# A change to a kernel

A Trainium2 kernel in raw Bass. Each change is traced through the code before it is run; then its result is given, and at the end why.

## The inputs

From the reference program:

~~~python
D_MODEL = 1024
BATCH = 1
SEQ = 256
DEPTH = 2
CHUNK = 64
Q_BLOCK = 128
EPS = 1e-6
HEAD_DIM = 64
FOX_HEADS = 8
FOX_W = FOX_HEADS * HEAD_DIM
SB_HEADS = 8
SB_W = SB_HEADS * HEAD_DIM
MLA_HEADS = 8
MLA_Q_RANK = 384
MLA_KV_RANK = 256
MLA_NOPE = 64
MLA_ROPE = 32
MLA_V = 64
MLA_W = MLA_HEADS * MLA_V
ROPE_BASE = 10000.0
N_BRANCH = 3
D_FF = -(-8 * D_MODEL // (3 * 256)) * 256
SPLIT_WIDTHS = (3 * FOX_W, FOX_HEADS, MLA_Q_RANK, MLA_KV_RANK, MLA_ROPE, 3 * SB_W, N_BRANCH * D_MODEL)
IN_WIDTH = int(sum(SPLIT_WIDTHS))
SPLIT_POINTS = [int(p) for p in np.cumsum(SPLIT_WIDTHS)[:-1]]
GRID_W = 64
CTX_LEN = 256
NEG_INF = -1e30
NA_HEADS = 8
NA_HEAD_DIM = 64
NA_WIDTH = NA_HEADS * NA_HEAD_DIM
NA_KH = 8
NA_KW = 16
SGU_GROUPS = 8
SGU_WIDTH = D_MODEL - NA_WIDTH
SGU_GROUP_DIM = SGU_WIDTH // SGU_GROUPS
SGU_CHUNK = 128
HYB_IN = 3 * NA_WIDTH + 2 * SGU_WIDTH
RET_HEADS = 8
RET_QK_DIM = D_MODEL // RET_HEADS
RET_V_DIM = 2 * RET_QK_DIM
RET_CHUNK = 128
D_FF_2 = 2816
def setup_inputs(seed=0):
    out = dict(first_inputs(seed))
    for name, value in second_inputs(seed + 1).items():
        if name != "x":
            out[name + "_2"] = value
    return out
def setup_inputs(seed=0):
    import zlib
    import numpy as np
    out = dict(_drawn_inputs(seed))
    spreads = {}
    factors = {'b_ada': 3.357,
     'g_mla_q': 8.0,
     'g_mla_kv': 4.997,
     'na_rpb_2': 27.712,
     'ffn_conv_b_2': 5.203,
     'sgu_b_2': 2.843}
    for name, (base, spread) in spreads.items():
        noise = np.random.default_rng([zlib.crc32(name.encode()), seed]).standard_normal(out[name].shape)
        drawn = base * np.exp(spread * noise) if base else spread * noise
        out[name] = __import__('jax').numpy.asarray(drawn.astype(out[name].dtype))
    for name, factor in factors.items():
        out[name] = (out[name] * factor).astype(out[name].dtype)
    return out
~~~

## The kernel

This version passes the check below. Parts that the changes do not touch are left out, as marked.

~~~python
from contextlib import ExitStack
import numpy as np
import concourse.bass as bass
from concourse import mybir
F32 = mybir.dt.float32
F32R = mybir.dt.float32r
BF16 = mybir.dt.bfloat16
I32 = mybir.dt.int32
ACT = mybir.ActivationFunctionType
ALU = mybir.AluOpType
AX = mybir.AxisListType
P = 128
T = 256
D = 1024
KD = D // P
DEPTH = 2
H = 8
DH = 64
W = H * DH
# ... lines 20 to 27 left out
N_ADA = 6 * KD
N_COND = 3
ADA_EARLY = 2 * KD
# ... lines 31 to 34 left out
TILES_PER_PANEL = 8
PANEL = TILES_PER_PANEL * TILE
RING = 7
# ... lines 38 to 43 stand in the diff
PANELS_1 = -(-TILES_1 // TILES_PER_PANEL)
assert PANELS_1 % RING == 0
PAR1 = {}
for _name, _n in (("b_ada", N_ADA), ("g_mix", KD), ("g_ffn", KD), ("g_q", KQ), ("g_kv", KKV), ("b_fox", 1)):
# ... lines 48 to 57 left out
for _name, _n in (("b_ada", N_ADA), ("norm_g", 4 * KD), ("conv_w", CONV * 2 * FT), ("conv_b", 2 * FT)):
# ... lines 59 to 66 left out
PANELS_2 = [t // TILES_PER_PANEL for t in TILES_2]
assert all(t % TILES_PER_PANEL == 0 for t in (TILES_1, *TILES_2))
# ... lines 69 to 91 left out
def retention_constants():
    key = np.arange(T2).reshape(4, P).T[:, :, None]
    q = np.arange(T)[None, None, :]
    ahead = np.where(key < T, q - key, q - key + T2)
    behind = np.where(key < T, key - q, key - q)
    dist = np.stack([np.maximum(ahead, 0), np.maximum(behind, 0)], 1).reshape(P, 8, T)
    mask = np.stack([ahead >= 0, behind >= 0], 1)[:, :, 0:2, :].reshape(P, 4, T)
# ... lines 99 to 118 left out
def panels(tiles):
    t = np.concatenate(tiles)
    pad = -len(t) % TILES_PER_PANEL
    if pad:
        t = np.concatenate([t, np.zeros((pad, P, P), np.float32)])
    return t.reshape(-1, TILES_PER_PANEL, P, P).transpose(0, 2, 1, 3).reshape(-1, P, PANEL)
def tape_block1(i, l):
# ... lines 126 to 144 left out
    gate = stationary(sec[6])
    ends = [0, H + 3, 2 * H + 3, STEPS]
    for b, n in enumerate(("w_o_fox", "w_o_mla", "w_o_sb")):
        out += [gate[ends[b] * KD:ends[b + 1] * KD], stationary(i[n][l])]
    out += [stationary(i["w_out"][l])]
# ... lines 150 to 154 left out
def tape_block2(i, j):
    out = []
    if j == 0:
        q, k, v, su, sg = np.split(i["hyb_w_in_2"][0], 5, axis=1)
        out += [streaming(sg), stationary(q), stationary(k), stationary(su), streaming(v), stationary(i["hyb_w_out_2"][0])]
    else:
        w = i["ret_w_in_2"][0]
        q, k, v, g = np.split(w, [D, 2 * D, 2 * D + H * RV], axis=1)
        out += [stationary(q), stationary(k), streaming(v), stationary(g), stationary(i["ret_w_out_2"][0])]
    w, w_out = stationary(i["ffn_w_in_2"][j]), i["ffn_w_out_2"][j]
    for c, (first, last) in enumerate(parts_of(j)):
        for f in made_before(j, c):
            out += [w[f * KD:(f + 1) * KD], w[(FT + f) * KD:(FT + f + 1) * KD]]
        out += [stationary(w_out[first * P:last * P])]
# ... lines 169 to 184 left out
class Signal:
    def __init__(self, sem, per_layer):
        self.sem, self.per_layer = sem, per_layer
    def __call__(self, n, layer=0):
        assert 0 <= n < 2 * self.per_layer
        return self.sem, layer * self.per_layer + n + 1
def branch_at(i):
    b, rest = divmod(i - H - 2, H)
# ... lines 193 to 242 left out
def two_blocks(nc, tape, ada_first_in, adas, consts, par1, cond_in, pos_in, x_in, par2_in, misc_in, ctx_in, bias_in,
               sgu_w_in, sgu_b_in, axial, dist_in, mask_in, out):
    n_panels = tape.shape[0]
# ... lines 246 to 251 left out
    with ExitStack() as ctx:
        def sb(name, *shape, dt=F32):
            return ctx.enter_context(nc.sbuf_tensor(name, [P, *shape], dt))
        def semaphore(name):
# ... lines 256 to 258 left out
        with nc.sbuf_tensor("ring", [P, RING, PANEL], F32) as ring:
            pass
        ring_l = sb("ring_l", RING, PANEL, dt=F32R)
        ring_r = sb("ring_r", RING, PANEL, dt=F32R)
        x = sb("x", KD, T2)
        cst = sb("cst", n_const)
        par1_all = sb("par1_all", DEPTH, N_PAR1)
        par = sb("par", N_PAR1)
# ... lines 267 to 278 left out
        with nc.sbuf_tensor("work", [P, WORK + (ADA_SLOTS + N_COND) * D], F32) as work:
# ... lines 280 to 324 left out
        cond = at(ada_at, N_COND, D)
# ... lines 326 to 334 left out
        sb_qk, sb_v = carve(2 * WT, T), carve(2, W)
# ... lines 336 to 369 left out
        na_qk = carve(2 * WT, T2)
# ... lines 371 to 404 left out
        ret_g = u2[:, :, T:T2]
# ... lines 406 to 414 left out
        landed = [semaphore(f"panel_landed{s}") for s in range(RING)]
        rounded = semaphore("panel_rounded")
        rounded_first = semaphore("panel_rounded_first")
        parted = semaphore("panel_parted")
        panel_used = semaphore("panel_used")
        ada_landed = [semaphore(f"ada_landed{s}") for s in range(ADA_SLOTS)]
        loaded = {n: semaphore(f"loaded_{n}") for n in ("cst", "par1", "cond", *(f"ada{q}" for q in range(ADA_FIRST_PARTS)),
# ... lines 422 to 427 left out
        ADA_LATE = N_ADA - ADA_EARLY
# ... lines 429 to 481 left out
        for n, branch in enumerate(("fox", "sb", "mla")):
# ... lines 483 to 494 left out
        for f in range(KD):
# ... lines 496 to 498 left out
            FREED[f"w_out{f}"], FREED[f"down{f}"] = (x_mixed, f), (x_ready, KD + f)
        for f in range(FT):
            FREED[f"ffn_gate{f}"], FREED[f"ffn_up{f}"] = (ffn_prod, f), (ffn_whole, f)
        LAST_IN_BANK = {GROUP[name] % BANKS: FREED[name] for name in ORDER[-BANKS:]}
        assert all(freed is x_ready for freed, _ in LAST_IN_BANK.values())
# ... lines 504 to 508 left out
        ROOT = {name: n for n, name in enumerate(("norm0", "norm1", "post0", "norm2", "post1", "norm3", "post2", "norm4", "post3"))}
        group2_done = signal("group2_done", len(ORDER2))
        ADA2_PAIRS = (6, 9)
        ADA2_BEFORE = N_ADA - 2 * FT
        assert ADA2_BEFORE == 2 * ADA_SLOTS
        def ada2_beside(f):
            return range(ADA_LATE + ADA2_BEFORE + 2 * f, ADA_LATE + ADA2_BEFORE + 2 * f + 2)
        ada2_made = signal("ada2_made", 2 * ADA_LATE + 2 * ADA_EARLY + ADA_LATE)
# ... lines 517 to 591 left out
        for j in range(2):
            for f in range(FT):
                for n in range(2):
                    FREED2[f"conv{j}_{f}_{n}"] = (conv_made, (j * FT + f) * 2 + n)
        for f in range(2 * WT):
            FREED2[f"na_qk{f}"] = (na_qk_made, f)
        for f in range(4):
            FREED2[f"sgu_g{f}"], FREED2[f"sgu_u{f}"] = (sgu_copied, f), (sgu_copied, 4 + f)
            FREED2[f"na_v{f}"], FREED2[f"mix{f}"] = (na_v_made, f), (mix_biased, f)
# ... lines 601 to 609 left out
        for f in range(RVT):
            FREED2[f"ret_g{f}"] = (ret_g_made, f)
# ... lines 612 to 631 left out
        def ada_slot(t):
            return ada_slots[:, t % ADA_SLOTS, :]
        def ada_last(t):
            return t if t < ADA_LATE else ADA_LATE + 2 * (t - ADA_LATE) + 1
        def ada2_conds(t):
            return 2 if t < N_ADA else 1
# ... lines 638 to 643 stand in the diff
            for s in range(RING):
                if s == 2:
                    sp.wait_ge(loaded[f"ada{ADA_FIRST_PARTS - 1}"], 16)
                sp.dma_start(ring[:, s, :], tape[s]).then_inc(landed[s], 16)
            with sp.Fori(1, n_panels // RING) as turn:
                for s in range(RING):
                    sp.wait_ge(panel_used, turn * RING + (s - RING + 1))
                    sp.dma_start(ring[:, s, :], tape[bass.ds(turn * RING + s, 1), :, :].rearrange("a p n -> p (a n)"))\
                        .then_inc(landed[s], 16)
# ... lines 653 to 659 left out
        def _(pool):
            for s in range(RING):
                pool.wait_ge(landed[s], 16)
# ... lines 663 to 673 stand in the diff
            base = [0]
            def take(n):
                panel, first = divmod(tile_at[0], TILES_PER_PANEL)
                slot = panel % RING
                if first == 0:
                    pe.wait_ge(parted, base[0] + panel + 1)
                assert first + n <= TILES_PER_PANEL
                tile_at[0] += n
                cols = slice(first * TILE, (first + n) * TILE)
                return ring_r[:, slot, cols], ring_l[:, slot, cols], first + n == TILES_PER_PANEL
# ... lines 684 to 694 left out
            def stream(dsts, blocks, ready=None):
# ... lines 696 to 709 left out
                            last.append(mm)
# ... lines 711 to 720 stand in the diff
                        pe.wait_ge(*freed(n, l))
# ... lines 722 to 733 left out
                def project(name, moving, ready=None):
                    linear(open_bank(name)[:, 0:T], moving, ready).then_inc(group_done.sem, 1)
                    READ[name] = tile_at[0] // TILES_PER_PANEL
                def values(branch, src_r, src_l, n_k):
                    names = [f"{branch}_v{b}" for b in range(2)]
# ... lines 739 to 741 left out
                    READ[names[-1]] = tile_at[0] // TILES_PER_PANEL
                pe.wait_ge(loaded["cst"], 16)
                stat("stat_mix", [(squared, k, sq[:, k, :]) for k in range(KD)])
                project("fox_f", uk, lambda k: u_made(k, l))
# ... lines 746 to 754 left out
                for f in range(2 * WT):
                    project(f"sb_qk{f}", uk)
# ... lines 757 to 767 left out
                def score(s):
# ... lines 769 to 788 left out
                    else:
                        pe.wait_ge(*qk_made(3 * WT + t, l))
                        pe.matmul(dst[:, 0:T], lhsT=sb_qk[r, WT + t, 0:P], rhs=sb_qk[r, t, 0:T], start=True, stop=True)
                        mm = pe.matmul(dst[:, T:3 * P], lhsT=sb_qk[r, WT + t, P:T], rhs=sb_qk[r, t, P:T],
# ... lines 793 to 824 left out
                for i in range(STEPS + 3):
                    if i < STEPS:
                        score(i)
                        project(f"gate{i}", uk)
                    b = branch_at(i)
                    if b is not None:
                        pe.wait_ge(*y_made((b + 1) * H - 1, l))
                        for f in range(KD):
                            project(f"branch{b}_{f}", pairs(y_r, y_l, WT))
# ... lines 834 to 837 left out
                for f in range(KD):
                    project(f"w_out{f}", pairs(mix_r, mix_l, KD), (lambda k: mix_made(k, l)) if f == 0 else None)
                stat("stat_ffn", [(squared, KD + k, sq[:, k, :]) for k in range(KD)])
                for f in range(FT):
                    project(f"ffn_gate{f}", uk, (lambda k: u_made(KD + k, l)) if f == 0 else None)
                    project(f"ffn_up{f}", uk)
                for f in range(KD):
                    project(f"down{f}", pairs(hidden_r, hidden_l, FT), (lambda k: hidden_made(k, l)) if f == 0 else None)
# ... lines 846 to 851 stand in the diff
                    pe.wait_ge(*freed(n))
                return bank2(name)
            def project2(name, moving, ready=None):
                n = moving[0][0].shape[-1]
                linear(open2(name)[:, 0:n], moving, ready).then_inc(group2_done.sem, 1)
                READ2[name] = tile_at[0] // TILES_PER_PANEL
# ... lines 858 to 863 left out
            def values2(names, ready=None):
# ... lines 865 to 867 left out
                READ2[names[-1]] = tile_at[0] // TILES_PER_PANEL
            def feed_forward2(j):
# ... lines 870 to 875 left out
                for c, (first, last) in enumerate(parts_of(j)):
                    for f in made_before(j, c):
                        for half in range(2):
                            ready = (lambda k: u2_made((m - 1) * KD + k)) if f == half == 0 else None
                            project2(f"conv{j}_{f}_{half}", uk, ready)
# ... lines 881 to 888 left out
            for f in range(2 * WT):
                project2(f"na_qk{f}", uk)
# ... lines 891 to 894 left out
            for t in range(WT):
                dst = open2(f"mix{t}")
# ... lines 897 to 903 left out
            def na_scores(n):
                h, r = n % H, slice(64 * (n % 2), 64 * (n % 2) + 64)
                q_t, k_t = na_qk[r, h // 2, :], na_qk[r, WT + h // 2, :]
# ... lines 907 to 949 left out
            for f in range(KD):
                project2(f"out0_0_{f}", pairs(branches_r, branches_l, KD))
            stat2("post0", y2_squared, 0, YSQ_OF[0], T2)
            feed_forward2(0)
            assert tile_at[0] == TILES_2[0]
# ... lines 955 to 960 left out
            for f in range(RVT):
                project2(f"ret_g{f}", pairs(u2_r, u2_l, KD, slice(0, T)))
# ... lines 963 to 973 left out
            def ret_values(h):
# ... lines 975 to 978 left out
                for half in range(2):
                    for k in range(4):
                        c0 = h * RV + half * P
                        mm = pe.matmul(dst[:, half * T:(half + 1) * T], lhsT=ret_v[:, k, c0:c0 + P],
                                       rhs=decayed[:, h % 2, k, :], start=(k == 0), stop=(k == 3))
                mm.then_inc(group2_done.sem, 1)
            def ret_sum(name, sig, h, src):
                dst = open2(f"{name}{h}")[:, 0:T]
                pe.wait_ge(*sig(h))
                for half in range(2):
                    mm = pe.matmul(dst, lhsT=const("ones"), rhs=src[:, half, :], start=(half == 0), stop=(half == 1))
# ... lines 990 to 1002 left out
            stat2("post2", y2_squared, 2, YSQ_OF[2], T)
            feed_forward2(1)
            assert tile_at[0] == sum(TILES_2)
        @block.scalar
        def _(act):
            base = [0]
            made = [RING]
            def round_panels(n):
# ... lines 1011 to 1018 stand in the diff
                act.wait_ge(*sig(3 * n, *l))
# ... lines 1020 to 1022 left out
            act.dma_start(cond.rearrange("p a n -> p (a n)"), cond_in.partition_broadcast(P)).then_inc(loaded["cond"], 16)
# ... lines 1024 to 1029 left out
            act.dma_start(par1_all[:, :, :], par1).then_inc(loaded["par1"], 16)
            act.dma_start(par2[:, :, :], par2_in).then_inc(loaded["par2"], 16)
            act.dma_start(misc[:, :], misc_in).then_inc(loaded["misc"], 16)
            act.wait_ge(loaded["cond"], 16)
            sigmoid(cond_e, cond, prep_act, 0)
            act.wait_ge(*prep(9))
            act.activation(rope_s[:, :], rope_0[:, 0, :], ACT.Sin).then_inc(prep_act.sem, 1)
# ... lines 1037 to 1044 stand in the diff
                    if name in READ:
                        round_panels(READ[name] + RING)
# ... lines 1047 to 1051 left out
                def queries_keys(branch, dst, beside=None):
                    for f in range(2 * WT):
                        if beside is not None:
                            beside(f)
                        act.wait_ge(*done(f"{branch}_qk{f}", l))
                        act.activation(dst[:, f, :], bank(f"{branch}_qk{f}")[:, 0:T], ACT.Copy,
                                       scale=DH ** -0.5 if f < WT else 1.0).then_inc(qk_made.sem, 1)
                        finished(f"{branch}_qk{f}")
# ... lines 1060 to 1063 left out
                    act.wait_ge(*log_mean(which, l))
                    act.activation(dst, dst, ACT.Exp, scale=-0.5).then_inc(rstd_made.sem, 1)
# ... lines 1066 to 1072 stand in the diff
                    act.activation(sq[:, k, :], xt[:, k, :], ACT.Square).then_inc(squared.sem, 1)
                inverse_rms(0, "stat_mix", D)
                shifted(0, 0)
                act.wait_ge(*done("fox_f", l))
                act.activation(fox_l[0:H, :], bank("fox_f")[0:H, 0:T], ACT.Abs, bias=par_of("b_fox")[0:H, :])\
# ... lines 1078 to 1082 left out
                finished("fox_f")
# ... lines 1084 to 1098 left out
                queries_keys("sb", sb_qk, lambda f: round_latent(f - 1) if f else None)
# ... lines 1100 to 1140 left out
                for i in range(STEPS + 3):
                    if 2 * i < ADA_LATE:
                        load_ada(2 * i)
                        load_ada(2 * i + 1)
                    if i < STEPS:
                        first_half(i)
                        act.wait_ge(*done(f"gate{i}", l))
                        if i >= SIGMAS:
                            act.wait_ge(*gated_made(i - SIGMAS, l))
                        sigmoid(sigma[:, i % SIGMAS, :], bank(f"gate{i}")[:, 0:T], gate_soft, i, l)
                        finished(f"gate{i}")
                    b = branch_at(i)
                    if b is not None:
                        for f in range(KD):
                            finished(f"branch{b}_{f}")
# ... lines 1156 to 1159 left out
                    if 2 <= i < STEPS + 2:
                        b, h = divmod(i - 2, H)
                        r = slice(64 * (h % 2), 64 * (h % 2) + 64)
                        if b > 0 and h == 0:
                            act.wait_ge(*done(f"branch{b - 1}_{KD - 1}", l))
# ... lines 1165 to 1167 left out
                for k in range(KD):
                    finished(f"w_out{k}")
# ... lines 1170 to 1176 left out
                for f in range(FT):
                    if f < ADA_EARLY:
                        load_ada(ADA_LATE + f)
                    act.wait_ge(*done(f"ffn_gate{f}", l))
                    if f >= 3:
                        act.wait_ge(*ffn_prod(f - 3, l))
                    sigmoid(ffn_e[:, f % 3, :], bank(f"ffn_gate{f}")[:, 0:T], ffn_soft, f, l)
                    finished(f"ffn_gate{f}")
                    if f >= 1:
                        round_hidden(f - 1)
                    finished(f"ffn_up{f}")
                round_hidden(FT - 1)
                for f in range(KD):
                    finished(f"down{f}")
                round_panels(PANELS_1 + RING)
                made[0] = RING
            base[0] = DEPTH * PANELS_1
            def finished2(name):
                act.wait_ge(*done2(name))
                if name in READ2:
                    round_panels(min(READ2[name] + RING, sum(PANELS_2)))
# ... lines 1198 to 1203 left out
            def load_ada2(t):
                if t >= ADA_SLOTS:
                    act.wait_ge(*ada2_made(ada2_last(t - ADA_SLOTS)))
                act.dma_start(ada_slot(t), adas[DEPTH * N_ADA + t]).then_inc(ada_landed[t % ADA_SLOTS], 16)
# ... lines 1208 to 1242 left out
            def feed_forward2(j, beside):
                n, conv, raw = (T2, wide_conv, wide_h) if j == 0 else (T, thin_conv, thin_h)
# ... lines 1245 to 1280 left out
            act.wait_ge(*x_ready(KD - 1, DEPTH))
# ... lines 1282 to 1290 left out
            def queries_keys():
                for f in range(2 * WT):
                    act.wait_ge(*done2(f"na_qk{f}"))
# ... lines 1294 to 1309 left out
            for half, name in enumerate(("sgu_g", "sgu_u")):
                for f in range(4):
# ... lines 1312 to 1315 left out
                    if f % 2 == 1:
                        act.wait_ge(*sgu_copied(4 * half + f))
# ... lines 1318 to 1328 left out
            for n in range(*ADA2_PAIRS):
# ... lines 1330 to 1378 left out
            load_ada2_pair(ADA2_PAIRS[1])
            outputs(0, 0, 1, lambda f: load_ada2_pair(ADA2_PAIRS[1] + f + 1) if ADA2_PAIRS[1] + f + 1 < ADA_LATE // 2 else None)
            load_ada2_pair(ADA_LATE // 2)
            norm_in(2, lambda k: x2_made(k), 3)
            load_ada2_pair(ADA_LATE // 2 + 1)
# ... lines 1384 to 1412 left out
            for f in range(RVT):
                act.wait_ge(*done2(f"ret_g{f}"))
                act.activation(ret_g[:, f, :], bank2(f"ret_g{f}")[:, 0:T], ACT.Copy).then_inc(ret_g_made.sem, 1)
                finished2(f"ret_g{f}")
                if f % 4 == 3:
# ... lines 1418 to 1423 left out
                    sigmoid(ret_e[:, c % 2], ret_g[:, 4 * c:4 * c + 4, :], ret_soft, c)
            for i in range(H + 6):
# ... lines 1426 to 1451 left out
                if 0 <= i - 5 < H:
                    h = i - 5
                    act.wait_ge(*ret_gated(h))
                    act.activation(gated_r[:, 2 * h:2 * h + 2, :], ret_g[:, 2 * h:2 * h + 2, :], ACT.Copy).then_inc(ret_round.sem, 1)
# ... lines 1456 to 1458 left out
        @block.vector
# ... lines 1460 to 1465 stand in the diff
                    dve.wait_ge(*before)
                dve.scalar_tensor_tensor(ada_junk[:, :], t, 1.0, vector, ALU.mult, ALU.mult, accum_out=sums).then_inc(sig.sem, 1)
            turn = 2 * np.pi
            part1 = 6.28125
            part2 = float(np.float32(np.round((turn - part1) * 2 ** 20) / 2 ** 20))
            part3 = float(turn - part1 - part2)
# ... lines 1472 to 1479 left out
            dve.tensor_scalar(kk, ang, 1.0 / turn, whole, ALU.mult, ALU.add).then_inc(prep.sem, 1)
            dve.wait_ge(*prep(2))
            dve.tensor_scalar(kk, kk, whole, None, ALU.subtract).then_inc(prep.sem, 1)
# ... lines 1483 to 1494 left out
            dve.tensor_tensor(cond, cond, cond_e, ALU.mult).then_inc(prep.sem, 1)
# ... lines 1496 to 1501 left out
            for t in range(ADA_EARLY):
                ada_product(ada_first[:, t, :], ada_sums[:, t, 0:1], cond[:, 0, :], ada_early,
                            ada_early(t - 1) if t else None, (loaded[f"ada{t * ADA_FIRST_PARTS // ADA_EARLY}"], 16))
# ... lines 1505 to 1511 stand in the diff
                def ada(t):
                    landed_t = (ada_landed[t % ADA_SLOTS], l * (N_ADA // ADA_SLOTS * 16) + 16 * (t // ADA_SLOTS + 1))
                    late = t < ADA_LATE
# ... lines 1515 to 1521 stand in the diff
                    dve.tensor_tensor(mod[:, first:last, 0], ada_sums[:, first:last, 0], par_of("b_ada")[:, first:last], ALU.add)\
# ... lines 1523 to 1528 left out
                def normalised(n, gain, shift):
                    for i in range(KD + LAG):
# ... lines 1531 to 1536 left out
                        dve.wait_ge(*u_round(n * KD + k, l))
                        dve.scalar_tensor_tensor(u_l[:, k, :], sq[:, k, :], mod[:, shift * KD + k, 0:1],
# ... lines 1539 to 1548 stand in the diff
                        dve.tensor_tensor(rope_t[:, j, :], bank(name)[:, 0:T], table[:, :], ALU.mult)\
# ... lines 1550 to 1562 stand in the diff
                    .then_inc(fox_low.sem, 1)
                dve.wait_ge(*fox_low(0, l))
                dve.wait_ge(*fox_soft(2, l))
                dve.tensor_tensor_scan(neg_cum[0:H, :], fox_l[0:H, :], fox_t[0:H, :], 0.0, ALU.add, ALU.subtract)\
                    .then_inc(cum_made.sem, 1)
# ... lines 1568 to 1573 stand in the diff
                        dve.scalar_tensor_tensor(latent[:, k0 + k, :], latent[:, k0 + k, :], par_of(g)[:, k:k + 1],
# ... lines 1575 to 1580 stand in the diff
                for f in range(2):
                    rotate(1 + f, f"q_rope{f}", f"q_swap{f}", q_rope[:, f, :])
                values(2, "mla", mla_v)
                halves = (slice(0, P), slice(P, 3 * P))
                def logits(s):
# ... lines 1586 to 1603 left out
                    dve.scalar_tensor_tensor(log_beta[:, s % 3, :], src, 0.0, soft[:, s % 3, :], ALU.min, ALU.subtract)\
                        .then_inc(beta_made.sem, 1)
                    dve.wait_ge(*beta_made(h, l))
                    dve.tensor_tensor(log_keep[:, s % 3, :], log_beta[:, s % 3, :], src, ALU.subtract)\
# ... lines 1608 to 1618 left out
                def mix_rest(f):
                    dve.wait_ge(*mix_round(f, l))
# ... lines 1621 to 1626 stand in the diff
                        if b == 0:
                            dve.tensor_tensor(merged[:, f, :], bank(f"branch0_{f}")[:, 0:T], s, ALU.mult)\
# ... lines 1629 to 1633 left out
                        gated_at = bank(f"branch{b}_{f}")[:, T:T2]
                        dve.tensor_tensor(gated_at, bank(f"branch{b}_{f}")[:, 0:T], s, ALU.mult)\
# ... lines 1636 to 1639 left out
                        if b == N_BRANCH - 1 and f >= LAG:
                            mix_rest(f - LAG)
# ... lines 1642 to 1647 stand in the diff
                    if branch_at(i) is not None:
                        branch_gate(branch_at(i))
# ... lines 1650 to 1654 left out
                    if 2 * i < ADA_LATE:
                        ada(2 * i)
                        ada(2 * i + 1)
                    if 2 <= i < STEPS + 2:
# ... lines 1659 to 1661 left out
                        rest(y_l[r, h // 2, :], bank(f"pv{i - 2}")[r, 0:T], y_r[r, h // 2, :]).then_inc(y_made.sem, 1)
# ... lines 1663 to 1668 left out
                    mix_rest(f)
                dve.wait_ge(*ada_made(ADA_LATE - 1, l))
# ... lines 1671 to 1676 stand in the diff
                dve.wait_ge(*rstd_made(3, l))
                dve.wait_ge(*x_mixed(KD - 1, l))
                normalised(1, gs_ffn, 3)
                def hidden_rest(f):
                    dve.wait_ge(*hidden_round(f, l))
# ... lines 1682 to 1691 stand in the diff
                    if f >= 1:
                        hidden_rest(f - 1)
                    if f < ADA_EARLY:
# ... lines 1695 to 1700 stand in the diff
            def ada2(t):
                landed_t = (ada_landed[t % ADA_SLOTS], DEPTH * (N_ADA // ADA_SLOTS * 16) + 16 * (t // ADA_SLOTS + 1))
                n_cond = ada2_conds(t)
                for c in range(n_cond):
                    n = ada2_last(t) - (n_cond - 1 - c)
                    to = (ADA_EARLY + t) % N_ADA
                    ada_product(ada_slot(t), ada_sums[:, to, c:c + 1], cond[:, 1 + c, :], ada2_made,
                                ada2_made(n - 1) if n else ada_made(ADA_LATE + 2 * ADA_EARLY - 1, DEPTH - 1), landed_t)
            def ada2_pairs(first, last):
                for t in range(2 * first, 2 * last):
                    ada2(t)
# ... lines 1712 to 1726 left out
            def norm_in(m, kind, chunk):
# ... lines 1728 to 1733 left out
                for n in range(KD + LAG):
# ... lines 1735 to 1743 left out
                    for cols, c in halves_of(m):
                        a = dve.scalar_tensor_tensor(u2_l[:, k, cols], SQ_OF[m][:, k, cols], mod[:, chunk * KD + k, c:c + 1],
                                                     u2_r[:, k, cols].bitcast(F32), ALU.add, ALU.subtract)
# ... lines 1747 to 1761 left out
            def feed_forward2(j, beside):
                n, conv, raw = (T2, wide_conv, wide_h) if j == 0 else (T, thin_conv, thin_h)
# ... lines 1764 to 1766 left out
                def taps(f):
                    for half in range(2):
                        g = 2 * (j * FT + f) + half
# ... lines 1770 to 1775 stand in the diff
                        dve.wait_ge(*conv_left(g))
                        dve.scalar_tensor_tensor(dst[:, :, 0:T - 1], src[:, :, 1:T], par2_of(j, "conv_w", 4 * FT + at, 1),
                                                 dst[:, :, 0:T - 1], ALU.mult, ALU.add).then_inc(conv_made.sem, 1)
                def glu(f):
                    g = j * FT + f
                    e, gate, up = conv[:, 2, f % 2, :], conv[:, 0, f % 2, :], conv[:, 1, f % 2, :]
                    dve.wait_ge(*conv_soft(3 * g + 2))
                    dve.tensor_tensor(gate, gate, e, ALU.mult).then_inc(conv_silu.sem, 1)
# ... lines 1784 to 1787 left out
                    dve.tensor_tensor(raw[:, f % 2, :], gate, up, ALU.mult).then_inc(conv_whole.sem, 1)
                parted_at = [0]
                def rests(n):
                    while parted_at[0] < n:
# ... lines 1792 to 1794 left out
                        rest(h_l[:, f % slots, :], raw[:, f % 2, :], h_r[:, f % slots, :]).then_inc(hidden2_made.sem, 1)
                for c, (first, last) in enumerate(parts_of(j)):
# ... lines 1797 to 1805 left out
                    rests(last)
# ... lines 1807 to 1812 stand in the diff
            dve.wait_ge(loaded["misc"], 16)
            dve.wait_ge(loaded["par2"], 16)
            dve.wait_ge(*x_ready(KD - 1, DEPTH))
# ... lines 1816 to 1824 left out
            def gelu(c):
# ... lines 1826 to 1828 left out
                dve.wait_ge(*gelu_poly(c))
# ... lines 1830 to 1837 stand in the diff
            dve.wait_ge(*ln_steps(0))
            dve.tensor_scalar(ln_sum, ln_sum, 1.0 / W, None, ALU.mult).then_inc(ln_steps.sem, 1)
            dve.wait_ge(*ln_steps(1))
            for b in range(4):
                dve.tensor_scalar(gating[:, b, :], gating[:, b, :], ln_sum[:, b:b + 1], None, ALU.subtract)\
                    .then_inc(ln_steps.sem, 1)
            dve.wait_ge(*ln_root(1))
# ... lines 1845 to 1854 stand in the diff
                if t >= 2:
                    dve.wait_ge(*mix_whole(t - 2))
                dve.tensor_tensor(s.rearrange("p (b q) -> p b q", b=4), bank2(f"mix{t}").rearrange("p (b q) -> p b q", b=4),
# ... lines 1858 to 1863 stand in the diff
                rest(branches_l[:, WT + t, :], sgu_in[:, t, :], branches_r[:, WT + t, :]).then_inc(mix2_made.sem, 1)
# ... lines 1865 to 1893 left out
            for i in range(2 * H + 3):
# ... lines 1895 to 1898 left out
                if i >= 3:
                    n = i - 3
                    h, r = n % H, slice(64 * (n % 2), 64 * (n % 2) + 64)
                    cols = slice(0, T) if n < H else slice(T, T2)
# ... lines 1903 to 1909 stand in the diff
            gain2(0, 2, 7)
# ... lines 1911 to 1913 left out
            ada2_pairs(ADA_LATE // 2, (ADA_LATE + ADA2_BEFORE) // 2)
# ... lines 1915 to 1920 left out
            dve.wait_ge(*ada2_made(ada2_last(ADA_LATE + N_ADA - 1)))
            modulation2(1, 0, N_ADA, 0)
# ... lines 1923 to 1925 left out
            dve.wait_ge(loaded["axial"], 32)
# ... lines 1927 to 1932 stand in the diff
                if f >= H:
# ... lines 1934 to 1940 left out
            def decays(h):
# ... lines 1942 to 1945 left out
                        .then_inc(decay_masked.sem, 1)
# ... lines 1947 to 1954 stand in the diff
            dve.wait_ge(*ret_silu(3))
            for i in range(H + 6):
# ... lines 1957 to 1972 left out
                if 0 <= i - 4 < H:
                    h = i - 4
                    dve.wait_ge(*ret_root(h))
                    for half in range(2):
                        a = dve.scalar_tensor_tensor(ret_o[:, h % 3, half, :], ret_o[:, h % 3, half, :],
                                                     misc_of("gn_g")[:, 2 * h + half:2 * h + half + 1], ret_rstd[:, h % 2, :],
# ... lines 1979 to 1982 left out
                    g = ret_g[:, 2 * h:2 * h + 2, :]
# ... lines 1984 to 1986 left out
                if 0 <= i - 5 < H:
                    h = i - 5
# ... lines 1989 to 1997 stand in the diff
    from concourse.bass_utils import run_bass_kernel_spmd
    i = {k: np.asarray(v) for k, v in inputs.items()}
    tape = np.concatenate([tape_block1(i, l) for l in range(DEPTH)] + [tape_block2(i, j) for j in range(2)])
    adas = np.concatenate([ada_tape(w) for w in (i["w_ada"][0], i["w_ada"][1], i["ada_w_2"][0], i["ada_w_2"][1])])
    par1 = np.zeros((P, DEPTH, N_PAR1), np.float32)
    for l in range(DEPTH):
# ... lines 2004 to 2008 left out
    par2 = np.zeros((P, DEPTH, N_PAR2), np.float32)
    for j in range(DEPTH):
# ... lines 2011 to 2019 left out
    feed = {
        "tape": tape,
        "ada_first": np.ascontiguousarray(adas[:ADA_EARLY].transpose(1, 0, 2)),
        "adas": adas[ADA_EARLY:],
        "consts": np.concatenate(list(shape_constants().values()), 1),
        "par1": par1,
        "cond": np.concatenate([i["c"][0], i["c_2"][0], i["c_ctx_2"]]),
# ... lines 2027 to 2045 left out
~~~

## The check

Each version is built for the chip and then run in the instruction-level simulator with its race detector on. The run must end, and the outputs must be finite and agree with the reference within bounds. A version can fail by a data race, a semaphore race, a deadlock, NaN or inf, wrong values, a read of memory that it has not written, or a refusal by the build. The simulator fills memory that was never written with NaN and refuses most reads of bytes that still belong to an earlier tile. The race detector takes semaphore waits and drains, with what follows from them, as order. Queue order serves between TensorE's matmuls and transposes, except in the row-tile case below; on another engine it does not order a compute instruction's write after an earlier compute instruction's read, whatever the distance. It also counts as data races, when nothing orders them, two engines on one PSUM bank and 32-partition quadrant, reads included; two matmuls from different row tiles of one tiling mode into one bank and quadrant; and two Pool instructions in which different Q7 cores both read or both write the same 16 partitions, the cores being counted from each operand's start partition. A wait on an engine's compute instruction covers its earlier compute instructions. Most reads of SBUF or PSUM bytes last written under another tensor's name are refused, padding included.

## Change 1, to the kernel above

~~~diff
--- before.py
+++ after.py
@@ -38,6 +38,7 @@
 BANKS = 8
 SIGMAS = 11
 LAG = 2
+AHEAD = 6
 STEPS = N_BRANCH * H
 TILES_1 = (KD + 3 * 4 * KD + KQ * KD + KKV * KD + 2 * KD + 3 * 4 * KD + (4 + 2 + 2) * KQ + 8 * KKV
            + 3 * KD * KD + 3 * KD * WT + KD * KD + 2 * FT * KD + KD * FT)
@@ -638,6 +639,7 @@
         def ada2_last(t):
             return sum(ada2_conds(n) for n in range(t + 1)) - 1
         READ, READ2 = {}, {}
+        START, START2 = {}, {}
         block = ctx.enter_context(nc.Block())
         @block.sync
         def _(sp):
@@ -663,11 +665,6 @@
                 pool.tensor_copy(ring_r[:, s, :], ring[:, s, :]).then_inc(rounded_first, 1)
                 pool.wait_ge(rounded_first, s + 1)
                 pool.tensor_tensor(ring_l[:, s, :], ring[:, s, :], ring_r[:, s, :].bitcast(F32), ALU.subtract).then_inc(parted, 1)
-            with pool.Fori(1, n_panels // RING) as turn:
-                for s in range(RING):
-                    pool.wait_ge(rounded, turn * RING + (s - RING + 1))
-                    pool.tensor_tensor(ring_l[:, s, :], ring[:, s, :], ring_r[:, s, :].bitcast(F32), ALU.subtract)\
-                        .then_inc(parted, 1)
         @block.tensor
         def _(pe):
             tile_at = [0]
@@ -711,10 +708,11 @@
                 return last
             def pairs(r, l, n, cols=slice(None)):
                 return [(r[:, k, cols], l[:, k, cols]) for k in range(n)]
-            with pe.Fori(0, DEPTH) as l:
-                base[0] = l * PANELS_1
+            for l in range(DEPTH):
+                base[0], tile_at[0] = l * PANELS_1, 0
                 uk = pairs(u_r, u_l, KD)
                 def open_bank(name):
+                    START[name] = tile_at[0] // TILES_PER_PANEL
                     g = GROUP[name]
                     if g >= BANKS:
                         freed, n = FREED[ORDER[g - BANKS]]
@@ -846,6 +844,7 @@
                 assert tile_at[0] == TILES_1
             base[0], tile_at[0] = DEPTH * PANELS_1, 0
             def open2(name):
+                START2[name] = tile_at[0] // TILES_PER_PANEL
                 g = GROUP2[name]
                 if g >= BANKS:
                     freed, n = FREED2[ORDER2[g - BANKS]]
@@ -1011,8 +1010,7 @@
                 while made[0] < n:
                     q = made[0]
                     made[0] += 1
-                    act.wait_ge(landed[q % RING], base[0] // RING * 16 + 16 * (q // RING + 1) if isinstance(base[0], int)
-                                else layer * (PANELS_1 // RING * 16) + 16 * (q // RING + 1))
+                    act.wait_ge(landed[q % RING], base[0] // RING * 16 + 16 * (q // RING + 1))
                     act.activation(ring_r[:, q % RING, :], ring[:, q % RING, :], ACT.Copy).then_inc(rounded, 1)
             def sigmoid(dst, src, sig, n, *l):
                 act.activation(dst, src, ACT.Exp, scale=-1.0).then_inc(sig.sem, 1)
@@ -1037,8 +1035,7 @@
             act.activation(rope_c[:, :], rope_0[:, 1, :], ACT.Sin).then_inc(prep_act.sem, 1)
             act.add_instruction(mybir.InstLoadActFuncSet(act_func_set_id=LOG_EXP_SET, name=nc.get_next_instruction_name(),
                                                          engine=mybir.EngineType.Activation, ins=[], outs=[]))
-            with act.Fori(0, DEPTH) as l:
-                layer = l
+            for l in range(DEPTH):
                 base[0] = l * PANELS_1
                 def finished(name):
                     act.wait_ge(*done(name, l))
@@ -1066,7 +1063,7 @@
                 def load_ada(t):
                     if t >= ADA_SLOTS:
                         act.wait_ge(*ada_made(ada_last(t - ADA_SLOTS), l))
-                    act.dma_start(ada_slot(t), adas[bass.ds(l * N_ADA + t, 1), :, :].rearrange("a p n -> p (a n)"))\
+                    act.dma_start(ada_slot(t), adas[l * N_ADA + t])\
                         .then_inc(ada_landed[t % ADA_SLOTS], 16)
                 for k in range(KD):
                     act.wait_ge(*x_ready(k, l))
@@ -1460,6 +1457,19 @@
         def _(dve):
             def rest(dst, whole, rounded_part):
                 return dve.tensor_tensor(dst, whole, rounded_part.bitcast(F32), ALU.subtract)
+            split = [RING]
+            def split_panels(n):
+                if split[0] == RING and n > RING:
+                    dve.wait_ge(parted, RING)
+                while split[0] < min(n, n_panels):
+                    q = split[0]
+                    split[0] += 1
+                    dve.wait_ge(rounded, q - RING + 1)
+                    rest(ring_l[:, q % RING, :], ring[:, q % RING, :], ring_r[:, q % RING, :]).then_inc(parted, 1)
+            def ahead(name, l):
+                split_panels(l * PANELS_1 + START[name] + AHEAD)
+            def ahead2(name):
+                split_panels(DEPTH * PANELS_1 + START2[name] + AHEAD)
             def ada_product(t, sums, vector, sig, before, wait):
                 dve.wait_ge(*wait)
                 if before is not None:
@@ -1505,7 +1515,7 @@
             dve.wait_ge(loaded["par1"], 16)
             dve.wait_ge(*prep(13))
             dve.wait_ge(*ada_early(ADA_EARLY - 1))
-            with dve.Fori(0, DEPTH) as l:
+            for l in range(DEPTH):
                 before = const("before").unsqueeze(1).to_broadcast([P, 2, P])
                 def diagonals(t):
                     return t.rearrange("p (a b) -> p a b", b=P)[:, 0:3:2, :]
@@ -1515,7 +1525,7 @@
                     for c in range(1 if late else 2):
                         n = ada_last(t) - (0 if late else 1 - c)
                         to = ADA_EARLY + t if late else t - ADA_LATE
-                        vector = cond[:, 0, :] if late else cond[:, bass.ds(l + c, 1), :].rearrange("p a n -> p (a n)")
+                        vector = cond[:, 0, :] if late else cond[:, l + c, :]
                         ada_product(ada_slot(t), ada_sums[:, to, c:c + 1], vector, ada_made, ada_made(n - 1, l) if n else None,
                                     landed_t)
                 def modulation(first, last, n):
@@ -1539,10 +1549,12 @@
                                                  u_r[:, k, :].bitcast(F32), ALU.add, ALU.subtract).then_inc(u_made.sem, 1)
                 def values(n, branch, dst):
                     for b in range(2):
+                        ahead(f"{branch}_v{b}", l)
                         dve.wait_ge(*done(f"{branch}_v{b}", l))
                         dve.tensor_copy(dst[:, b, :], bank(f"{branch}_v{b}")).then_inc(v_made.sem, 1)
                 def rotate(n, straight, swapped, dst):
                     for j, (name, table) in enumerate(((straight, rope_c), (swapped, rope_s))):
+                        ahead(name, l)
                         dve.wait_ge(*done(name, l))
                         if n:
                             dve.wait_ge(*rope_made(n - 1, l))
@@ -1550,13 +1562,14 @@
                             .then_inc(rope_mul.sem, 1)
                     dve.wait_ge(*rope_mul(2 * n + 1, l))
                     dve.tensor_tensor(dst, rope_t[:, 0, :], rope_t[:, 1, :], ALU.add).then_inc(rope_made.sem, 1)
-                dve.tensor_copy(par[:, :], par1_all[:, bass.ds(l, 1), :].rearrange("p a n -> p (a n)"))\
+                dve.tensor_copy(par[:, :], par1_all[:, l, :])\
                     .then_inc(mod_made.sem, 1)
                 dve.wait_ge(*mod_made(0, l))
                 modulation(0, ADA_EARLY, 1)
                 gain(gs_mix, "g_mix", 1, 2)
                 dve.wait_ge(*rstd_made(0, l))
                 normalised(0, gs_mix, 0)
+                ahead("fox_f", l)
                 dve.wait_ge(*done("fox_f", l))
                 dve.wait_ge(*fox_soft(0, l))
                 dve.tensor_scalar(fox_t[0:H, :], bank("fox_f")[0:H, 0:T], par_of("b_fox")[0:H, :], 0.0, ALU.add, ALU.min)\
@@ -1568,6 +1581,7 @@
                 values(0, "fox", fox_v)
                 rotate(0, "k_rope", "k_swap", k_rope)
                 for which, g, k0, n in ((1, "g_q", 0, KQ), (2, "g_kv", KQ, KKV)):
+                    ahead("sb_qk0", l)
                     dve.wait_ge(*rstd_made(which, l))
                     for k in range(n):
                         dve.wait_ge(*lat_made(k0 + k, l))
@@ -1575,6 +1589,7 @@
                                                  rstds[which % 3],
                                                  ALU.mult, ALU.mult).then_inc(lat_norm.sem, 1)
                 for k in range(KQ + KKV):
+                    ahead(f"sb_qk{k + 1}", l)
                     dve.wait_ge(*lat_round(k, l))
                     rest(lat_l[:, k, :], latent[:, k, :], lat_r[:, k, :]).then_inc(lat_parted.sem, 1)
                 values(1, "sb", sb_v)
@@ -1621,6 +1636,7 @@
                     rest(mix_l[:, f, :], merged[:, f, :], mix_r[:, f, :]).then_inc(mix_made.sem, 1)
                 def branch_gate(b):
                     for f in range(KD):
+                        ahead(f"branch{b}_{f}", l)
                         dve.wait_ge(*done(f"branch{b}_{f}", l))
                         dve.wait_ge(*gate_soft(3 * (b * KD + f) + 2, l))
                         s = sigma[:, (b * KD + f) % SIGMAS, :]
@@ -1642,6 +1658,7 @@
                 dve.wait_ge(*rope_made(2, l))
                 for i in range(STEPS + 3):
                     if i < STEPS:
+                        ahead(f"gate{i}", l)
                         logits(i)
                     if i < 2 * H:
                         normalise(i)
@@ -1671,6 +1688,7 @@
                 modulation(ADA_EARLY, N_ADA, 3)
                 gain(gs_ffn, "g_ffn", 4, 4)
                 for f in range(KD):
+                    ahead(f"w_out{f}", l)
                     dve.wait_ge(*done(f"w_out{f}", l))
                     dve.scalar_tensor_tensor(xt[:, f, :], bank(f"w_out{f}")[:, 0:T], mod[:, 2 * KD + f, 0:1], xt[:, f, :],
                                              ALU.mult, ALU.add).then_inc(x_mixed.sem, 1)
@@ -1682,10 +1700,12 @@
                     rest(hidden_l[:, f, :], ffn_h[:, f % 3, :], hidden_r[:, f, :]).then_inc(hidden_made.sem, 1)
                 for f in range(FT):
                     slot = f % 3
+                    ahead(f"ffn_gate{f}", l)
                     dve.wait_ge(*ffn_soft(3 * f + 2, l))
                     dve.tensor_tensor(ffn_gu[:, slot, :], ffn_e[:, slot, :], bank(f"ffn_gate{f}")[:, 0:T], ALU.mult)\
                         .then_inc(ffn_prod.sem, 1)
                     dve.wait_ge(*ffn_prod(f, l))
+                    ahead(f"ffn_up{f}", l)
                     dve.wait_ge(*done(f"ffn_up{f}", l))
                     dve.tensor_tensor(ffn_h[:, slot, :], ffn_gu[:, slot, :], bank(f"ffn_up{f}")[:, 0:T], ALU.mult)\
                         .then_inc(ffn_whole.sem, 1)
@@ -1695,6 +1715,7 @@
                         ada(ADA_LATE + f)
                 hidden_rest(FT - 1)
                 for f in range(KD):
+                    ahead(f"down{f}", l)
                     dve.wait_ge(*done(f"down{f}", l))
                     dve.scalar_tensor_tensor(xt[:, f, :], bank(f"down{f}")[:, 0:T], mod[:, 5 * KD + f, 0:1], xt[:, f, :],
                                              ALU.mult, ALU.add).then_inc(x_ready.sem, 1)
@@ -1770,6 +1791,7 @@
                         at = half * FT + f
                         src = bank2(f"conv{j}_{f}_{half}")[:, 0:n].rearrange("p (s t) -> p s t", s=spans)
                         dst = conv[:, half, f % 2, :].rearrange("p (s t) -> p s t", s=spans)
+                        ahead2(f"conv{j}_{f}_{half}")
                         dve.wait_ge(*conv_mid(g))
                         dve.scalar_tensor_tensor(dst[:, :, 1:T], src[:, :, 0:T - 1], par2_of(j, "conv_w", at, 1),
                                                  dst[:, :, 1:T], ALU.mult, ALU.add).then_inc(conv_left.sem, 1)
@@ -1807,6 +1829,7 @@
                     if c > 0:
                         for f in range(KD):
                             name, y = f"out{1 + 2 * j}_{c}_{f}", Y_OF[1 + 2 * j][:, f, :]
+                            ahead2(name)
                             dve.wait_ge(*done2(name))
                             dve.wait_ge(*(y2_copied(KD + f) if c == 1 else y2_added((c - 2) * KD + f)))
                             dve.tensor_tensor(y, y, bank2(name)[:, 0:n], ALU.add).then_inc(y2_added.sem, 1)
@@ -1830,8 +1853,10 @@
                 dve.tensor_tensor(t, t, part, ALU.mult).then_inc(gelu_in.sem, 1)
                 dve.wait_ge(*gelu_soft(3 * c + 2))
                 dve.tensor_tensor(part, part, t, ALU.mult).then_inc(gelu_made.sem, 1)
+            ahead2("sgu_g3")
             gelu(0)
             gelu(1)
+            ahead2("na_qk0")
             dve.wait_ge(*gelu_made(1))
             gating = sgu_in[:, WT:2 * WT, :]
             dve.tensor_reduce(ln_sum, gating, AX.X, ALU.add).then_inc(ln_steps.sem, 1)
@@ -1845,10 +1870,14 @@
             for b in range(4):
                 dve.tensor_scalar(gating[:, b, :], gating[:, b, :], ln_rstd[:, b:b + 1], None, ALU.mult)\
                     .then_inc(ln_made.sem, 1)
-            ada2_pairs(0, ADA2_PAIRS[0])
+            for n in range(ADA2_PAIRS[0]):
+                ahead2(f"na_qk{n + 2}")
+                ada2_pairs(n, n + 1)
+            ahead2("sgu_u3")
             gelu(2)
             gelu(3)
             for t in range(WT):
+                ahead2(f"mix{t}")
                 dve.wait_ge(*done2(f"mix{t}"))
                 dve.wait_ge(*gelu_made(3))
                 s = mix_t[:, t % 2, :]
@@ -1858,6 +1887,7 @@
                                   sgu_b[:, t, :].unsqueeze(1).to_broadcast([P, 4, P]), ALU.add).then_inc(mix_biased.sem, 1)
                 dve.wait_ge(*mix_biased(t))
                 dve.tensor_tensor(sgu_in[:, t, :], s, sgu_in[:, t, :], ALU.mult).then_inc(mix_whole.sem, 1)
+            ahead2("na_v3")
             ada2_pairs(*ADA2_PAIRS)
             for t in range(WT):
                 dve.wait_ge(*mix2_round(t))
@@ -1903,7 +1933,10 @@
                     dve.wait_ge(*na_y_round(n))
                     rest(branches_l[r, h // 2, cols], bank2(f"na_pv{n}")[r, 0:T], branches_r[r, h // 2, cols])\
                         .then_inc(na_y_made.sem, 1)
-            ada2_pairs(ADA2_PAIRS[1], ADA_LATE // 2)
+            for n in range(ADA2_PAIRS[1], ADA_LATE // 2):
+                ahead2(f"out0_0_{n - ADA2_PAIRS[1]}")
+                ada2_pairs(n, n + 1)
+            ahead2("post0")
             dve.wait_ge(*ada2_made(ada2_last(ADA_LATE - 1)))
             modulation2(0, ADA_EARLY, N_ADA, 3)
             gain2(0, 1, 5)
@@ -1927,6 +1960,7 @@
             for f in range(2 * H):
                 name = f"ret_qk{f}"
                 a, b = ret_t[:, 2 * (f % 4), :], ret_t[:, 2 * (f % 4) + 1, :]
+                ahead2(name)
                 dve.wait_ge(*done2(name))
                 if f >= 4:
                     dve.wait_ge(*rot_made(f - 4))
@@ -1947,8 +1981,10 @@
                 dve.wait_ge(*decay_masked(2 * h + 1))
                 dve.tensor_tensor(fwd, fwd, bwd, ALU.add).then_inc(decay_made.sem, 1)
             dve.wait_ge(loaded["mask"], 16)
+            ahead2("ret_g0")
             decays(0)
             for c in range(4):
+                ahead2(f"ret_g{4 * c + 3}")
                 g = ret_g[:, 4 * c:4 * c + 4, :]
                 dve.wait_ge(*ret_soft(3 * c + 2))
                 dve.tensor_tensor(g, g, ret_e[:, c % 2], ALU.mult).then_inc(ret_silu.sem, 1)
@@ -1989,9 +2025,11 @@
                     dve.wait_ge(*ret_round(h))
                     for k in range(2 * h, 2 * h + 2):
                         rest(gated_l[k], ret_g[:, k, :], gated_r[:, k, :]).then_inc(ret_parted.sem, 1)
+            ahead2("post2")
             norm_out(2, 1)
             norm_in(4, 2, 3)
             feed_forward2(1, lambda f: None)
+            ahead2("post3")
             norm_out(3, 3)
 def kernel(**inputs):
     import concourse.bacc as bacc
~~~

### Trace

1. The diff, in order.
 - `AHEAD = 6`. `START`/`START2` record the panel at which each bank's name opens.
 - Pool loses the `Fori` that wrote `ring_l`. Its first seven panels stay.
 - PE, ACT and DVE replace `Fori(0, DEPTH)` by Python loops, so `base[0]`, `l`, `adas[...]`, `cond[...]` and `par1_all[...]` become static. PE resets `tile_at[0]`.
 - ACT's `landed` wait keeps one formula.
 - DVE gains `split_panels`, which waits on `rounded`, writes `ring_l` and increments `parted`. `ahead`/`ahead2` calls are spread through both blocks.

2. Do the static forms keep the values? TILES_1 = 8+96+24+16+16+96+24+16+192+96+64+352+176 = 1176, so PANELS_1 = 147 = 21·7. For l=1, base 147 gives 147//7·16 = 336 on `landed`, the old 21·16. `adas[l*N_ADA + t]` is [P, D]. `cond[:, l + c, :]` reaches index 2 of 3. `par1_all[:, l, :]` is [P, N_PAR1]. PE's `tile_at` reset is needed now that the body is traced twice, and it is there. Shapes and counts agree.

3. Are all panels split, and none too many? Block 2 has 752 tiles (94 panels) and 1040 tiles (130), together 224. The total is 294+224 = 518 = 74·7. `min(n, n_panels)` caps DVE at 518, and ACT caps at `sum(PANELS_2)`. The removed Pool loop needed every one of 518 rounded, so none lacks its increment.

4. Could Pool's and DVE's increments of `parted` mix? DVE's first split runs `dve.wait_ge(parted, RING)`, so Pool's seven come first. Later increments come from DVE alone, in order. PE's wait for 3 is met only by Pool's third; its wait for 8 only by DVE's first. No semaphore race.

5. Memory order for panel q, slot q%7. ACT writes `ring_r` after `landed` and after the `done` of a name whose READ ≥ q−6, so PE has left panel q−7. DVE waits `rounded ≥ q−6`, which carries ACT's waits, then reads `ring` and `ring_r` and writes `ring_l`. PE waits `parted ≥ q+1`. The refill waits `panel_used`, which follows PE's wait on `parted`, hence DVE's read. For q=7: DVE waits rounded ≥ 1; for q=517: 511. PE's old read of `ring_l` and Pool's old write are covered through ACT's `done` wait and the wait in step 4. The operands are fp32 and F32R in SBUF, all from partition 0, the form most of DVE's other `rest` calls have. The Trainium skill's VectorE page says the DRAIN after every DVE op does not make a same-engine read-after-write safe; here DVE never reads `ring_l`.

6. The real question is deadlock, since DVE now blocks on ACT's rounding. `ahead(name)` asks for panels up to START+5. `round_panels(READ + 7)` makes that panel once ACT has finished a name with READ ≥ START−1. With 8-tile names that is the name two before. PE, for its part, needs DVE to have split what it consumes before DVE next blocks on PE.

7. Main loop of block 1. `ahead(gate5)` needs gate3 finished. ACT's iteration 3 needs `logits(3)` and `load_ada(6)`, whose slots (two, since 48−44 = 2·ADA_SLOTS) were made in DVE's iteration 2. At i=10, `ahead(branch0_7)` starts 3 panels after branch0_0 and needs branch0_3 finished, which ACT reaches after gate10; `logits(10)` precedes. i=11's `gated_made(0)` is made in DVE's iteration 10. Closed.

8. FFN of block 1. `ahead(ffn_gate f)` needs ffn_gate(f−1) finished; its sigmoid waits only for `ffn_prod(f−4)`. `ahead(ffn_up f)` needs ffn_up(f−1), behind `round_hidden(f−2)`, already whole. `down7` starts at tile 1154, panel 144, and splits through 149, with down6 (READ 144) sufficient. Each `down` spans under four panels, less than six. Layer 1 thus finds panels 147–149 split.

9. Latents: `ahead(sb_qk{k+1})` needs sb_qk{k−1} finished, whose `round_latent(k−2)` needs norms all made before that loop. The values spans are 4 panels at most, within six.

10. Start of block 2: layer 1's last `down` splits through global 296; sgu_g needs 294–297, and `ahead2("sgu_g3")` reaches at least 299, rounded by the layer's closing `round_panels(PANELS_1 + RING)`. `ahead2("na_qk0")` needs only sgu_g3 finished.

11. The pairs loop: before pair n, `ahead2(na_qk{n+2})` has START n+6 and needs READ ≥ n+5, which na_qk{n} gives. Would ACT load pair n+1 before finishing na_qk{n}, waiting on pair n? `load_ada2` does wait on the slot two back. ACT's lines 1294 to 1309 are left out; loading pair n there, or n+1 after `finished2`, is sound. This is the tightest place and stays open on the page.

12. `ahead2("sgu_u3")`: if the four are projected singly, START is 15 and needs sgu_u1 (READ 14), which ACT can finish before its exponentials wait for `gelu_in(2)`. Whether `mix{t}` opens before or after na_v is in left-out lines; if before, it needs only sgu_u2, which is past after `gelu(3)`.

13. out0_0: before pair 9+f, `ahead2(out0_0_f)` needs out0_0_{f−2} finished. ACT's beside for f−2 waits for pair 9+f−2, already made. `post0` has START 28 and needs out0_0_6, after the last conditional load. These close.

14. Retention: after `ret_qk15`, DVE reaches `ahead2("ret_g0")` and splits all 16 panels of v one after another; groups of four panels fit the seven-slot ring. `ret_g{4c+3}` needs ret_g{4c+1} finished, before chunk c's `ret_silu`. `post2` needs out2_0_7, which ACT evacuates from `gated` work already issued.

15. FFN of block 2: conv halves are one panel each, and `ahead2` needs earlier halves that precede the `conv_mid` DVE waits on anyway. The first part's outputs have no call, but the next conv call, or `ahead2("post3")`, starts beyond them and splits them first. Each later output has its own call. The last panels are reached by START+6.

16. Names: each `ahead` key seen goes through `project`, `project2`, `open_bank` or `open2`; the tensor block is traced before DVE's. `stat2` and `values2` openings are partly left out. No key seen is outside its range (na_qk7, out0_0_6, sb_qk5).

17. Weighing. No race or value fault appears: the subtraction is unchanged. The riskiest access is DVE's write of `ring_l`, closed by `dve.wait_ge(rounded, q - RING + 1)`. The remaining danger is a cycle at the na_qk pairs or mix, resting on unseen lines. The forecast is a pass, with deadlock as the alternative.

Verdict before the run: it passes the check (chance of passing: 73 in 100).

### Result

The version passed the check. It also gave the right result on a Trainium2 chip.

## Why change 1 passed

A near version deadlocked:

~~~text
DeadlockException: Deadlock detected!
simulate(): machine quiescent with 53 timeline(s) still parked — deadlock:
  core 0 I-12000: parked on SemWait { wait: SyncWait { sync_type: semaphore, id: 109, ant_name: Some("panel_parted"), wait_mode: sem_ge_imm, wait_value: Some(410), wait_reg: None }, receive_overhead_ns: 29 }
  core 0 I
~~~

From that version to this one:

~~~diff
--- before.py
+++ after.py
@@ -1982,4 +1982,5 @@
                 dve.tensor_tensor(fwd, fwd, bwd, ALU.add).then_inc(decay_made.sem, 1)
             dve.wait_ge(loaded["mask"], 16)
+            ahead2("ret_g0")
             decays(0)
             for c in range(4):
~~~

The riskiest place is the move of the split to DVE, because PE now needs DVE to split panels before DVE next blocks on later work. In the second block's retention half, the panels run from 294 + 94 = 388: `ret_qk0` to `ret_qk15` take 388 to 403, v takes 404 to 419, and `ret_g0` opens at 420. The call for `ret_qk15` splits up to 403 + 6 = 409, so `parted` stands at 409 and v's panel 409 is not split.

The near version lacks `ahead2("ret_g0")` before `decays(0)`. Its message shows a wait on `panel_parted` for 410, exactly the `base[0] + panel + 1` of panel 409. That waiter is PE: DVE waits on `parted` only for `RING`. The next split stood behind `decays(0)`, which likely waits for ACT work that follows v. Those lines are left out and the message does not print the rest.

With the line, DVE splits panels 409 to 425 first, each after `dve.wait_ge(rounded, q - RING + 1)`. PE can then read all of v, and ACT can round on. The deciding rule is in the code: each increment of `parted` that PE needs must come before DVE waits for anything that depends on that PE work.

The trace in hindsight. Step 14 touched the decisive call and closed it without asking what `decays(0)` would block on if the call were missing. It says DVE "splits all 16 panels of v one after another". In fact the calls up to `ret_qk15` had already split v's panels 404 to 408, and the call splits 409 to 425: 11 of v and 6 of g. Step 3 says "needed every one of 518 rounded". The removed loop waits for `rounded` only up to 511, since the first seven count on `rounded_first`. Step 17 names the na_qk pairs and mix as the remaining danger; the near version's run puts a real one at v. Steps 11 and 12 rested on left-out lines, and the pass settles their doubts about deadlock.

To carry over. When the split of a streamed panel moves onto an engine that also does dependent work, compute the last panel split before each blocking section and compare it with the last panel that TensorE must read for that section to be released.
